# A change to a kernel

A Trainium2 kernel in raw Bass. Each change is traced through the code before it is run; then its result is given, and at the end why.

## The inputs

From the reference program:

~~~python
D_MODEL = 1024
BATCH = 1
SEQ = 512
DEPTH = 1
DEC_BATCH = 8
DEC_SEQ = 4
PAST_LEN = 2048
PAGE_SIZE = 128
SSM_WIDTH = D_MODEL // 2
SSM_GROUP = 16
SSM_GROUPS = SSM_WIDTH // SSM_GROUP
SSM_STATE = 64
NSA_HEADS = 8
HEAD_DIM = 64
NSA_WIDTH = NSA_HEADS * HEAD_DIM
NSA_KV = 2
NSA_REP = NSA_HEADS // NSA_KV
KV_WIDTH = NSA_KV * HEAD_DIM
BLK = 64
N_SEL = 16
WINDOW = 512
Q_CHUNK = 64
ROT_DIM = HEAD_DIM // 4
ROPE_THETA = 500000.0
MEM_LEN = 256
X_HEADS = 4
X_HEAD_DIM = 128
X_WIDTH = X_HEADS * X_HEAD_DIM
D_FF = 4 * D_MODEL
N_IN = SSM_WIDTH + NSA_WIDTH + 6 * KV_WIDTH + 3 * NSA_HEADS + 2 * D_MODEL
EPS = 1e-6
NEG_INF = -1e30
FORCE_SCORE = 1e4
F32 = jnp.float32
kernel_name = 'hybrid_s5_nsa_decode_step'
~~~

The reference program's inputs, by name, type and shape:

~~~text
x_prompt: float32 [1, 512, 1024]
x_sample: float32 [8, 4, 1024]
cache_nsa_kv: float32 [1, 160, 128, 4, 2, 64]
cache_win_kv: float32 [1, 8, 512, 2, 2, 64]
state_ssm: float32 [1, 8, 32, 64, 2]
cache_mem_kv: float32 [1, 8, 256, 2, 4, 128]
page_table: int32 [8, 16]
mem_prompt: float32 [1, 256, 1024]
g_mix_pre: float32 [1, 1024]
w_in: float32 [1, 1024, 3864]
ssm_lam_re: float32 [1, 32, 64]
ssm_lam_im: float32 [1, 32, 64]
ssm_log_dt: float32 [1, 32]
ssm_b_re: float32 [1, 32, 64, 16]
ssm_b_im: float32 [1, 32, 64, 16]
ssm_c_re: float32 [1, 32, 16, 64]
ssm_c_im: float32 [1, 32, 16, 64]
ssm_d: float32 [1, 512]
w_glu: float32 [1, 512, 512]
b_glu: float32 [1, 512]
cmp_pe_k: float32 [1, 64, 64]
w_cmpk1: float32 [1, 4096, 64]
w_cmpk2: float32 [1, 64, 64]
cmp_pe_v: float32 [1, 64, 64]
w_cmpv1: float32 [1, 4096, 64]
w_cmpv2: float32 [1, 64, 64]
w_br_ssm: float32 [1, 512, 1024]
w_br_nsa: float32 [1, 512, 1024]
w_out: float32 [1, 1024, 1024]
g_mix_post: float32 [1, 1024]
g_x_pre: float32 [1, 1024]
g_mem: float32 [1, 1024]
w_xq: float32 [1, 1024, 512]
w_xk: float32 [1, 1024, 512]
w_xv: float32 [1, 1024, 512]
w_xo: float32 [1, 512, 1024]
g_x_post: float32 [1, 1024]
g_mlp_pre: float32 [1, 1024]
w_up: float32 [1, 1024, 4096]
w_down: float32 [1, 4096, 1024]
g_mlp_post: float32 [1, 1024]
~~~

## The kernel

This version passes the check below. Parts that the changes do not touch are left out, as marked.

~~~python
import math
from contextlib import ExitStack
import numpy as np
import concourse.bass as bass
from concourse import mybir
F32 = mybir.dt.float32
F32R = mybir.dt.float32r
I32 = mybir.dt.int32
ALU = mybir.AluOpType
ACT = mybir.ActivationFunctionType
AX = mybir.AxisListType
P = 128
D = 1024
KD = D // P
TP, DB, DQ = 512, 8, 4
TS = DB * DQ
TOK = TP + TS
HALF = TOK // 2
NT = 5
PAST, PAGE = 2048, 128
PAGES = PAST // PAGE
NPOOL = 160
G_SSM, C_SSM, S_SSM = 32, 16, 64
GP = G_SSM // 2
# ... lines 25 to 27 left out
YROWS = NCH + DB
NH, HD, NKV, REP = 8, 64, 2, 4
# ... lines 30 to 62 left out
    half = 8
# ... lines 64 to 91 left out
def hybrid_decoder_layer(nc, A, O):
# ... lines 93 to 97 left out
    with ctx:
        sems = {}
        def sem(name):
            if name not in sems:
                sems[name] = ctx.enter_context(nc.semaphore(name))
            return sems[name]
# ... lines 104 to 117 left out
        def place(cols, at=None):
            if at is None:
                at = top[0]
# ... lines 121 to 129 left out
        actT = place(KD * TOK).rearrange("p (k t) -> p k t", k=KD)
# ... lines 131 to 133 left out
        kvt = place(NT * 768).rearrange("p (t c) -> p t c", t=NT)
        qT = place(REP * TOK).rearrange("p (r t) -> p r t", r=REP)
        kT = place(2 * TOK).rearrange("p (b t) -> p b t", b=2)
        gtk = place(NT * 24).rearrange("p (t c) -> p t c", t=NT)
        hz = place(2 * 2 * 68 * 2).rearrange("p (v g n h) -> p v g n h", v=2, g=2, n=68)
        kcT = place(272)
        STAGE0 = top[0]
        vc = place(DB * P).rearrange("p (b c) -> p b c", b=DB)
        vcp = place(P)
# ... lines 143 to 146 left out
        nsaT = place(4 * TOK).rearrange("p (k t) -> p k t", k=4)
        R = top[0]
        def C(name):
            o, n = _C[name]
            return consts[:, o:o + n]
        ident = C("ident")
# ... lines 153 to 157 left out
        psum = ctx.enter_context(nc.psum_tensor("banks", [P, 8, 512], F32))
        def bank(b, cols=512, at=0, rows=P):
            return psum[0:rows, b, at:at + cols]
# ... lines 161 to 213 left out
        CU = 4
# ... lines 215 to 229 left out
        pe_rows = place(2 * HD, R + 8992).rearrange("p (v d) -> p v d", v=2)
        cbias = sm(2)
        p_sb = place(2048, R).rearrange("p (s g c) -> p s g c", s=2, g=2)
        pT = place(2048, R + 2048).rearrange("p (s g c) -> p s g c", s=2, g=2)
        nmx = place(64, R + 4096)
        rsum = place(64, R + 4160)
        pscale = place(64, R + 4224)
        pc_s = place(256, R + 8736)
        kc_bd = kcT[:, 256:272]
        v_bd = p_sb[0:64, 0, 0, :].rearrange("p (r c) -> p r c", r=REP)
        pcT = p_sb[0:64, 0, 1, :]
# ... lines 241 to 264 left out
        HA, HB = slice(0, TP // 2), slice(TP // 2, TOK)
        NA, NB = TP // 2, TOK - TP // 2
# ... lines 267 to 353 left out
        def bn_parts(c0, n, k0=0):
# ... lines 355 to 399 left out
        unit = {name: i for i, name in enumerate(units)}
# ... lines 401 to 431 left out
        def split_freed(n):
# ... lines 433 to 435 left out
            if kind == "gate":
                return sem("lin_done"), unit["gate", 15] + 1
# ... lines 438 to 440 left out
        def freed(i):
# ... lines 442 to 444 left out
            if kind in ("bs", "bn", "bs+bn"):
                name = {("bs", 0): ("bsA", 3), ("bn", 0): ("bnA", 3), ("bs", 1): ("bsB", 7), ("bn", 1): ("bnB", 7),
                        ("bs", 2): ("bsB", 3), ("bn", 2): ("bnB", 3), ("bs+bn", 0): ("bnB", 5)}[kind, c]
                return (sem("late_mm"), late_at[name] + 1) if name in late_at else (sem("lin_done"), GATES + branch_at[name] + 1)
            per = 4 if kind == "glu" else 2
            return sem("lin_done"), unit[(kind, min(per * c + per - 1, 14) if kind == "in" else per * c + per - 1)] + 1
# ... lines 451 to 454 left out
        square_at = {name: i for i, name in enumerate(squares)}
# ... lines 456 to 464 left out
        proj_at = {name: i for i, name in enumerate(projs)}
# ... lines 466 to 469 left out
        def sample_head(h):
            b0 = pair_bank(("SO", 0))
            return psum[:, b0:b0 + 2, h * P:(h + 1) * P].rearrange("p s (j r) -> p s j r", r=32)[:, :, :, h * DQ:(h + 1) * DQ]
        def half_of(half):
            return (HA, NA) if half == "A" else (HB, NB)
        outs_done = sem("outputs_stored")
        n_out = [0]
        STEPS = 4 * 4 * 4
        def h_tiles(t):
            p = HID_AT[t % 16]
            return hid0[:, p:p + 2, :]
        def store(eng, dst, src):
            eng.dma_start(dst, src).then_inc(outs_done, 16)
# ... lines 483 to 495 stand in the diff
                "vecs_T lam_T h0_T c_T lags_mm lags_T z_mm hfin_T "
                "kx_T so2_T y2_sq",
            "vector":
                "quarters_ready gains_ready half_angles lam_ready lam_out h0_out c_out bp_ready lags_ready roped "
                "q_roped h_ready hfin_ready ssm_states k_rows ssm_read v_rows "
                "pc_shifted pc_ready v_copied blocks_ready prompt_attn_done qbd_ready mn_lo act_lo qz_ready sp_max "
                "sp_ready y2_var",
            "scalar":
                "dt_ready sines lgs_out gtk_ready z_out pc_exp mn_hi act_hi spT_out",
            "gpsimd":
                "x_zeroed ones_set mhalf_set eps_set kc_zeroed zrow_set UM_padded w1a_zeroed w1b_zeroed qbd_zeroed qz_zeroed",
        }
        step_of = {n: (f"{e}_steps_done", i + 1) for e, names in once.items() for i, n in enumerate(names.split())}
        signalled = {}
        def step(name):
            return sem(step_of[name][0]), step_of[name][1]
        def signal(ins, name, n=1):
            if name in step_of:
                s, at = step_of[name]
                assert signalled.get(s, 0) == at - 1, (name, signalled)
                signalled[s] = at
                ins.then_inc(sem(s), 1)
            else:
                ins.then_inc(sem(name), n)
# ... lines 520 to 525 left out
            def wait(self):
                self.eng.wait_ge(self.sem, self.n)
# ... lines 528 to 541 left out
        def raw_pages(eng, j, known, first, last, arrived):
            if j == 2 or j == 3:
                eng.wait_ge(*step("h_ready"))
            elif j in (0, 1, 6):
                eng.wait_ge(*freed(index[(("gate", 4), ("gate", 5), ("glu", 0))[(0, 1, 6).index(j)]]))
# ... lines 547 to 555 left out
        def relay(eng, copy, j, half):
            u, k, slot = j // 4, j % 4, raw_slot(j)
            eng.wait_ge(sem(f"rows_in_{slot}"), 16 + 16 * SP_PAGES * raw_loads(j))
            eng.wait_ge(sem(f"more_rows_in_{slot}"), 16 * (PAGES - SP_PAGES) * raw_loads(j))
# ... lines 560 to 563 left out
        def sel_pages(eng, gg, kc, known):
# ... lines 565 to 570 left out
            else:
                eng.wait_ge(sem("cmp_done"), 2 * CU - (kc == 2))
# ... lines 573 to 582 left out
        def _(sp):
            nxt = [0]
            def weights(n=1):
                for _ in range(n):
# ... lines 587 to 590 left out
                    for dst, src in chunks[i][1]:
                        sp.dma_start(dst, src).then_inc(w_sem[i % RING], 16)
# ... lines 593 to 595 left out
            sp.dma_start(ident, A["consts"][:, 0:P]).then_inc(sem("ident_in"), 16)
# ... lines 597 to 629 left out
            def store_gate(m):
                sp.wait_ge(sem("lin_out"), 2 * (unit[("gate", m)] + 1))
# ... lines 632 to 660 left out
                            sp.dma_start(w2[h * 64:h * 64 + 64, v, :], A[name][0]).then_inc(sem("w2_in"), 16)
# ... lines 662 to 691 left out
            for m in EARLY:
                for g_, toks in ((gA, HA), (gB, HB)):
                    sp.dma_start(g_[m // 8][m % 8], gate_dram[(m - 6) * P:(m - 5) * P, toks]).then_inc(sem("gates_in"), 16)
# ... lines 695 to 742 left out
        def _(pool):
# ... lines 744 to 756 left out
            pool.wait_ge(sem("lin_out"), 2 * (unit[("in", 3)] + 1))
# ... lines 758 to 766 left out
            for dst, src in ((kv_prompt[0, 0].rearrange("(t p) z g d -> p t (z g d)", p=P), kvt[:, 0:4, 0:512]),
                             (kv_sample[0].rearrange("b q z g d -> (b q) (z g d)"), kvt[0:TS, 4, 0:512]),
                             (win_prompt[0, 0].rearrange("(t p) z g d -> p t (z g d)", p=P), kvt[:, 0:4, 512:768])):
                pool.dma_start(dst, src).then_inc(sem("kv_stored"), 16)
            for_b = win_sample[0].rearrange("b n z g d -> b n (z g d)")
            pool.dma_start(for_b[:, WIN - DQ:WIN, :], kvt[0:TS, 4, 512:768]).then_inc(sem("kv_stored"), 16)
# ... lines 773 to 795 left out
            for gg in range(NG2):
                sel_pages(pool, gg, 2, known)
                if gg == 0:
                    pool.wait_ge(sem("cmp2_mm"), CU)
# ... lines 800 to 837 left out
            pool.wait_ge(outs_done, n_out[0])
        @block.tensor
        def _(pe):
            own = Own(pe, "pe_steps")
            mm = pe.matmul
            def done_unit(name):
                return 2 * (unit[name] + 1)
            def linear(name, lhsT, rhs, K, M=P, last_of=None):
                u = unit[name]
                if u >= 2:
                    pe.wait_ge(sem("lin_out"), 2 * (u - 1))
# ... lines 849 to 858 left out
            def chunk(name, k, n):
                i = index[name]
                pe.wait_ge(w_sem[i % RING], arrived[i])
                return slot(i, k, n)
# ... lines 863 to 878 left out
            def back(m):
                M = P
                pe.wait_ge(sem("lin_out"), done_unit(("in", m)))
# ... lines 882 to 895 left out
            def gates(ms):
                for m in ms:
                    c = chunk(("gate", m // 2), KD, 256)
                    linear(("gate", m), lambda k: c[:, k, (m % 2) * P:(m % 2) * P + P], actT, KD)
# ... lines 900 to 907 left out
            for m in range(2, 15):
                c = chunk(("in", m // 2), KD, 256 if m < 14 else 24)
                if m == 14:
                    u = unit[("in", m)]
                    pe.wait_ge(sem("lin_out"), 2 * (u - 1))
# ... lines 913 to 964 left out
            pe.wait_ge(sem("lin_out"), done_unit(("gate", 6)))
# ... lines 966 to 988 left out
            for q in range(4):
                b0 = 4 + 2 * (q % 2)
                if q >= 2:
                    pe.wait_ge(sem("y_out"), 2 * (q - 1))
                if q == 3:
                    pe.wait_ge(sem("lin_out"), done_unit(("gate", 10)))
                    pe.wait_ge(*step("hfin_ready"))
                    for z in range(2):
                        pe.transpose(bank(2, P, z * P, rows=GP), hfp[:, z], ident)
                        ins = pe.transpose(bank(2, P, 256 + z * P), hfs[:, z], ident)
                    signal(ins, "hfin_T")
                for i in range(4):
                    gp = q * 4 + i
                    outs = [bank(b0 + m, P, i * P, rows=YROWS) for m in range(2)]
                    for m in range(2):
                        g = 2 * gp + m
                        mm(outs[m], UT[:, g, 0:YROWS], Tz[:, :, g * C_SSM:(g + 1) * C_SSM], start=True, stop=False)
                    for z in range(2):
                        for m in range(2):
                            ins = mm(outs[m], Z[m * 64:m * 64 + 64, z, gp, 0:YROWS], M2[m * 64:m * 64 + 64, z, gp],
# ... lines 1009 to 1011 left out
            pe.wait_ge(sem("lin_out"), done_unit(("gate", 11)))
            for n in range(8):
                if n in (0, 6):
                    pe.wait_ge(sem("y_out"), 6 + n // 3)
                if n >= 4:
                    pe.wait_ge(sem("yT_out"), n - 3)
                ct, half = n // 2, n % 2
                for j in range(4):
                    i = half * 4 + j
                    ins = pe.transpose(bank(YT_BANK[n % 4], YROWS, j * YROWS), y_sb[0:YROWS, L - 1 - i, ct * P:(ct + 1) * P],
                                       ident[0:YROWS, 0:YROWS])
                signal(ins, "yT_T")
            pe.wait_ge(*step("ssm_states"))
            c = chunk(("glu", 0), 4, 512)
            def glu_rows(m, k):
                if m == 0:
                    pe.wait_ge(sem("yT_out"), 2 * k + 2)
# ... lines 1029 to 1034 stand in the diff
                    part = d // 32
                    if d % 32 == 0:
                        pe.wait_ge(sem(f"w1_in_{part}"), 32 * (v + 1))
                        pe.wait_ge(*step(("w1a_zeroed", "w1b_zeroed")[part]))
                        pe.wait_ge(sem(f"relaid_{part}"), 4 * u + 4)
# ... lines 1040 to 1050 stand in the diff
                pe.wait_ge(sem("w2_in"), 64)
                w2v = w2[:, v, :]
                h = hz[:, u % 2]
# ... lines 1054 to 1128 stand in the diff
                    pe.wait_ge(sem("nsa_s_out"), gg)
                pe.wait_ge(*step("gtk_ready"))
                signal(mm(bank(6, 24), C("spread")[0:TS, gg * P:(gg + 1) * P], gtk[0:TS, 4, :], start=True, stop=True),
                       "gs_mm")
                pe.wait_ge(*step("qbd_ready"))
                for b in range(4):
                    ins = mm(psum[b * 32:b * 32 + 32, 7, 0:32], qbd[:, gg * 4 + b, :],
                             kcT[:, (gg * 4 + b) * 32:(gg * 4 + b) * 32 + 32], start=True, stop=True)
                signal(ins, "sc_s_mm")
                for u in range(5 + 1):
                    if u < 5:
                        kc = KC_ORDER[u]
                        for b in range(4):
# ... lines 1142 to 1148 left out
                            for i in range(4):
                                ins = pe.transpose(bank(KT_BANKS[b], P, i * P), keys_page(b, kc)[:, i, :], ident)
                            signal(ins, "k_used")
                    if u == 0:
                        pe.wait_ge(sem("pc_s_ready"), gg + 1)
                        signal(mm(bank(6, 32, 64), C("rows4"), pcs, start=True, stop=True), "imp_mm")
                    if u >= 1:
                        n4 = gg * 5 + u - 1
                        pe.wait_ge(sem("kt_out"), 4 * n4 + 4)
                        if n4 == 0:
                            pe.wait_ge(sem("lin_out"), done_unit(("gate", 0)))
                        if n4 >= 2:
                            pe.wait_ge(sem("s_out"), n4 - 1)
                        for b in range(4):
                            signal(mm(psum[b * 32:b * 32 + 32, 2 + n4 % 2, :], qbd[:, gg * 4 + b, :],
# ... lines 1164 to 1216 left out
                if gg == 0:
                    gates(range(2, 5))
                    pe.wait_ge(sem("lin_out"), done_unit(("gate", 4)))
# ... lines 1220 to 1244 left out
            for m in (14, 15):
                u = unit["gate", m]
                pe.wait_ge(sem("lin_out"), 2 * (u - 1))
# ... lines 1248 to 1254 left out
            def branch(name, m, b):
                kind, half = name[:2], name[2]
                toks, N = half_of(half)
                if half == "B" and m in (4, 5):
                    c, k0, c0 = chunk(("bs+bn", 0), KD, 256), 4 * (kind == "bn"), (m - 4) * P
                else:
                    c, k0, c0 = chunk((kind, 2 if half == "B" and m < 4 else m // 4), 4, 512), 0, m % 4 * P
# ... lines 1262 to 1265 left out
            for v in range(BR0):
                if v in (0, 2):
                    pe.wait_ge(sem("lin_out"), 2 * (GATES - 1 + v // 2))
# ... lines 1269 to 1303 left out
            def out_unit(half, m):
                toks, N = half_of(half)
                if m == 0:
                    pe.wait_ge(sem("a_ready"), 8 if half == "A" else 16)
                linear3(("out" + half, m), split_of("out" + half, m), m % 2 * P, KD, toks, N, sem("proj_out"),
                        proj_at["out" + half, m] + 1)
            def xo_unit(half, m):
                toks, N = half_of(half)
                if m == 0:
                    pe.wait_ge(sem("oT_lo"), 2 if half == "A" else 8)
                linear3(("xo" + half, m), split_of("xo" + half, m), m % 4 * P, 4, toks, N, sem("proj_out"),
                        proj_at["xo" + half, m] + 1)
            def xq_unit(half, m):
                toks, N = half_of(half)
                if m == 0:
                    pe.wait_ge(sem("c_lo"), 2 if half == "A" else 5)
                linear3(("xq" + half, m), split_of("xq" + half, m), m % 2 * P, KD, toks, N, sem("q_out"), m + 1 + 4 * (half == "B"))
# ... lines 1321 to 1340 left out
            def keys_T(b):
                pe.wait_ge(sem(f"k_win_{b % 3}"), 16 * NG2 + 16 * (b // 3 + 1))
                b0 = pair(("K", b), sem("kxsT_out"), b + 1)
# ... lines 1344 to 1347 left out
            def sample_scores(s_):
                b0 = late_bank(("SS", s_), sem("ss_out"), s_ + 1)
# ... lines 1350 to 1356 left out
            def scores(t):
                i = t
                pe.wait_ge(sem("q_out"), 4 if t < 2 else 8)
                b0 = pair(("S", t), sem("px_exp"), 4 * i + 4)
# ... lines 1361 to 1372 left out
            def heads_out(t):
                i = t
                b0 = late_bank(("OT", t), sem("oT_lo"), i + 1)
# ... lines 1376 to 1380 left out
            def up_unit(half, m):
                toks, N = half_of(half)
# ... lines 1383 to 1385 left out
                linear3(("up" + half, m), split_of("up" + half, m), m % 2 * P, KD, toks, N, sem("up_out"), i + 1)
# ... lines 1387 to 1459 left out
            b0 = late_bank(("SPT", 0), *step("spT_out"))
# ... lines 1461 to 1464 left out
            def sample_values(s_):
                b0 = late_bank(("SPV", s_), sem("so2_out"), s_ + 1)
# ... lines 1467 to 1478 left out
            b0 = pair(("SO", 0), sem("oT_lo"), 8)
# ... lines 1480 to 1532 left out
            for t in range(NT):
# ... lines 1534 to 1538 left out
                b0 = (2, 4, 6, 0, 2)[t]
# ... lines 1540 to 1543 left out
        def _(act):
# ... lines 1545 to 1556 left out
            def take(name, f, M=P):
                u = unit[name]
                act.wait_ge(sem("lin_done"), u + 1)
                for h in range(2):
                    signal(f(h, bank(2 * (u % 2) + h, (NA, NB)[h], rows=M), (HA, HB)[h]), "lin_out")
            def by_chunk(m):
                u = unit[("in", m)]
                act.wait_ge(sem("lin_done"), u + 1)
# ... lines 1565 to 1606 left out
            for i in range(6):
                act.wait_ge(sem("qk_T"), i + 1)
                dst = qT[:, i, 0:TP] if i < 4 else kT[:, i - 4, 0:TP]
# ... lines 1610 to 1644 left out
            for i in range(NPAIR + 2):
                if i < NPAIR and i % 8 == 7:
                    cmp_gelu(i // 8)
                if i >= 2:
                    j = i - 2
                    n = (PAIRS[j][0] + 1) * P
                    act.wait_ge(sem("p_T"), j + 1)
                    if j >= 2:
                        act.wait_ge(sem("pv_done"), j - 1)
                    signal(fn(pT[:, j % 2, :, 0:n], psum[:, 4:6, 0:n], ACT.Copy), "pT_ready")
                if i < NPAIR:
                    n = (PAIRS[i][0] + 1) * P
                    act.wait_ge(sem("mx_done"), i + 1)
                    if i == 0:
                        act.wait_ge(*step("ssm_read"))
                    for g in range(2):
                        at = 2 * i + g
# ... lines 1662 to 1665 left out
                if i == SC_AT + 2:
                    act.wait_ge(*step("pc_shifted"))
# ... lines 1668 to 1722 left out
            def merged_hi(half, m):
                e, toks = merge_at[half, m], half_of(half)[0]
# ... lines 1725 to 1732 left out
            def y_take(i, half, m):
                name = (("outA", "outB"), ("xoA", "xoB"))[i][half == "B"], m
                toks, N = half_of(half)
                act.wait_ge(sem("late_mm"), late_at[name] + 1)
                signal(fn((yTA if half == "A" else yTB)[:, m, :], bank(late_at[name] % 2, N), ACT.Copy), "proj_out")
            def q_take(half, m):
                toks, N = half_of(half)
# ... lines 1740 to 1742 left out
            def y_square(i, t):
                q = NT * i + TILES.index(t)
                n = tile_rows(t)
                b0 = pair_bank((f"y{i}", t))
                square(f"y{i}", t, psum[0:n, b0:b0 + 2, :].rearrange("p b c -> p (b c)"), xj, sem("post_T"), q + 1)
# ... lines 1748 to 1754 left out
            def keys_take(b):
                b0 = pair_bank(("K", b))
# ... lines 1757 to 1765 left out
            def exp(t):
                i, b0 = t, pair_bank(("S", t))
# ... lines 1768 to 1777 left out
            def up_take(half, m):
                toks, N = half_of(half)
# ... lines 1780 to 1941 left out
        def _(dve):
            own = Own(dve, "dve_steps")
            tt, ts, stt, cp = dve.tensor_tensor, dve.tensor_scalar, dve.scalar_tensor_tensor, dve.tensor_copy
            def link(ins):
                own(ins)
                own.wait()
# ... lines 1948 to 1956 left out
            def mark(name, *wait):
                own.wait()
                if wait:
                    dve.wait_ge(*wait)
                signal(dve.nop(), name)
            def bc(ap, shape):
                return ap.to_broadcast(shape)
# ... lines 1964 to 1996 left out
            def setup():
# ... lines 1998 to 2111 left out
                qt = [pwt[:, z * GP:(z + 1) * GP] for z in range(2)]
# ... lines 2113 to 2154 left out
            for m in range(4, 15):
# ... lines 2156 to 2158 left out
                dst = token_tile(m)
# ... lines 2160 to 2223 left out
            for n in range(8):
# ... lines 2225 to 2231 left out
                dst = y_sb[0:YROWS, :, n // 2 * 128:n // 2 * 128 + 128].rearrange("p i (g m c) -> p g m i c", g=4, m=2)[:, :, n % 2]
                signal(cp(dst, src), "y_out")
            def prompt_rows(v):
# ... lines 2235 to 2239 left out
                rows = kvt[:, 0:4, v * P:(v + 1) * P].rearrange("p n (g d) -> p d n g", g=2)
                for part in range(2):
                    ds = slice(part * 32, part * 32 + 32)
                    own(cp(relaid[part][:, :, RW - 1:RW], pe_rows[:, v, ds].unsqueeze(2)))
                    ins = cp(relaid[part][:, :, RW - 9:RW - 1].rearrange("p d (n g) -> p d n g", g=2), rows[:, ds])
# ... lines 2245 to 2248 left out
            for j in RAW_ORDER[0:4]:
                for half in range(2):
                    relay(dve, cp, j, half)
            prompt_rows(0)
            for m in range(4):
                dve.wait_ge(sem("lin_out"), 2 * (unit[("glu", m)] + 1))
                ins = tt(ssmT[:, m, :], yg[:, m, :], sg[:, m, :], ALU.mult)
                if m < 3:
                    own(ins)
            signal(ins, "ssm_read")
            def cmp_take(u):
                dve.wait_ge(sem("cmp2_mm"), u + 1)
                v, s0, first = u // 2, u % 2 * 4, u % 2 == 0
                if v == 1 and first:
                    for j in range(2):
                        dve.wait_ge(sem(f"gates_out_{j}"), 16 * 3)
                if v == 0:
                    if first:
# ... lines 2267 to 2280 stand in the diff
            S4 = lambda ap: ap.rearrange("p (q h n) -> p q h n", q=4, n=8)
# ... lines 2282 to 2290 stand in the diff
                    dve.wait_ge(*step("pc_exp"))
                    link(tt(S4(pc_s), S4(pc_s), cmask("cmul"), ALU.mult))
                    link(dve.tensor_reduce(pm, S3(pc_s), AX.X, ALU.add))
                    link(ts(pm, pm, 1e-30, None, ALU.max))
                if i == SC_AT + 4:
                    link(dve.reciprocal(pm, pm))
                    for qt in range(4):
                        p4 = pscale[:, 16 + 8 * qt:24 + 8 * qt].rearrange("p (r g) -> p r g", g=2)
                        own(tt(p4, p4, gate_v[:, qt, :, :, 0], ALU.mult))
# ... lines 2300 to 2361 stand in the diff
                s = slice(g * 64, g * 64 + 64)
                for r in range(REP):
                    own(cp(qbd[s].rearrange("p b (g q r) -> p b g q r", g=2, q=DQ)[:, :, g, :, r],
                           qT[s, r, TP:TOK].rearrange("p (b q) -> p b q", q=DQ)))
            own.wait()
            mark("qbd_ready")
            for gg in range(NG2):
                dve.wait_ge(sem("gs_mm"), gg + 1)
                link(tt(gtmp.rearrange("p (h j) -> p h j", j=3), bank(6, 24).rearrange("p (h j) -> p h j", j=3),
                        bc(C("hmask").unsqueeze(2), [P, NH, 3]), ALU.mult))
                link(dve.tensor_reduce(gs[:, gg, :], gtmp.rearrange("p (h j) -> p j h", j=3), AX.X, ALU.add))
                dve.wait_ge(sem("sc_s_mm"), gg + 1)
                signal(dve.tensor_reduce(sst[:, 0:1], bank(7, 32), AX.X, ALU.max, negate=True), "pcs_max")
                dve.wait_ge(sem("pcs_exp"), gg + 1)
                link(dve.reciprocal(sst[:, 1:2], sst[:, 1:2]))
                signal(ts(pcs, pcs, sst[:, 1:2], None, ALU.mult), "pc_s_ready")
                dve.wait_ge(sem("imp_mm"), gg + 1)
                link(cp(imp, bank(6, 32, 64)))
                nc_ = NBLK - 2
                bi = bc(imp[:, 1:31].unsqueeze(1), [P, nc_, nc_])
                bj = bc(imp[:, 1:31].unsqueeze(2), [P, nc_, nc_])
                k1, k2 = (r_.rearrange("p (j i) -> p j i", j=nc_) for r_ in (rk, rk2))
                own(tt(k1, bi, bj, ALU.is_gt))
                link(tt(k2, bi, bj, ALU.is_equal))
                link(tt(rk2, rk2, C("before"), ALU.mult))
                link(tt(rk, rk, rk2, ALU.add))
                own(dve.memset(selm, 0.0))
                link(dve.tensor_reduce(selm2, k1, AX.X, ALU.add))
                link(ts(selm[:, 1:31], selm2, NSEL - 3 - 0.5, NEG, ALU.is_gt, ALU.mult))
                dve.wait_ge(sem("pc_s_ready"), gg + 1)
                signal(ts(pcs, pcs, gs[:, gg, 0:1], None, ALU.mult), "pcg_ready")
                for u, kc in enumerate(KC_ORDER):
# ... lines 2394 to 2433 left out
                for g in range(2):
                    s = slice(g * 64, g * 64 + 64)
                    src = psum[s, 7, 384:512].rearrange("p (b g q r) -> p g r b q", b=4, g=2, q=DQ)[:, g]
                    dst = nsaT[s, :, TP + gg * 16:TP + gg * 16 + 16].rearrange("p r (b q) -> p r b q", q=DQ)
# ... lines 2438 to 2493 left out
            def merged_lo(half, m):
                e, toks = merge_at[half, m], half_of(half)[0]
                dve.wait_ge(sem("a_hi"), e + 1)
                signal(tt(A_lo[:, m, toks], (gA if half == "A" else gB)[0][m], A_hi[:, m, toks].bitcast(F32), ALU.subtract), "a_ready")
            def branch_take(name, m):
                v, N = branch_at[name, m], half_of(name[2])[1]
                if v < BR0:
                    b = branch_bank(v)
                    dve.wait_ge(sem("lin_done"), GATES + v + 1)
# ... lines 2503 to 2513 left out
            dve.wait_ge(sem("lin_out"), 2 * GATES)
# ... lines 2515 to 2528 left out
            def post(i, t):
# ... lines 2530 to 2534 left out
                b0 = pair_bank((f"y{i}", t))
# ... lines 2536 to 2551 left out
            def score_max(t):
                i, b0 = t, pair_bank(("S", t))
# ... lines 2554 to 2568 left out
            def heads_lo(t, at):
                v = late_at[("OT", t)]
                dve.wait_ge(sem("oT_hi"), at)
# ... lines 2572 to 2721 left out
            for t in range(NT):
                n, b0 = tile_rows(t), (2, 4, 6, 0, 2)[t]
# ... lines 2724 to 2746 left out
~~~

## The check

Each version is built for the chip and then run in the instruction-level simulator with its race detector on. The run must end, and the outputs must be finite and agree with the reference within bounds. A version can fail by a data race, a semaphore race, a deadlock, NaN or inf, wrong values, a read of memory that it has not written, or a refusal by the build. The simulator fills memory that was never written with NaN and refuses most reads of bytes that still belong to an earlier tile.

## Change 1, to the kernel above

~~~diff
--- before.py
+++ after.py
@@ -483,13 +483,13 @@
             n_out[0] += 16
         PAIRS = [(qt, r, br) for r in range(REP) for qt in (3, 0, 2, 1) for br in range(2)]
         NPAIR = len(PAIRS)
-        CMP_STEP = (0, 10, 21, 32, 40, 48, 56, 64)
-        SC_AT = 10
-        assert PAIRS[SC_AT][0] == 0
+        BLOCK_ROWS = {11: (0, 1), 19: (2, 3)}
+        SC_AT = 18
+        assert all(PAIRS[i][0] == 0 for i in BLOCK_ROWS)
         RELAY_AT = {}
         for _u in range(1, CU):
             for _k in range(4):
-                RELAY_AT.setdefault((0, 8 * _u - 5 + _k), []).append(4 * _u + _k)
+                RELAY_AT.setdefault((0, 8 * _u - 4 + _k), []).append(4 * _u + _k)
                 RELAY_AT.setdefault((1, 8 * _u + (0, 0, 1, 2)[_k]), []).append(4 * _u + _k)
         once = {
             "tensor":
@@ -1029,6 +1029,18 @@
                 return c[:, k, m * P:(m + 1) * P]
             for m in range(4):
                 linear(("glu", m), lambda k: glu_rows(m, k), yg, 4)
+            def gate_part(m, k0, k1):
+                u = unit["gate", m]
+                if k0 == 0:
+                    pe.wait_ge(sem("lin_out"), 2 * (u - 1))
+                    pe.wait_ge(sem("p_ready"), 2 * NPAIR)
+                c, b = chunk(("gate", m // 2), KD, 256), 2 * (u % 2)
+                for k in range(k0, k1):
+                    for h, toks in enumerate((HA, HB)):
+                        ins = mm(bank(b + h, (NA, NB)[h]), c[:, k, (m % 2) * P:(m % 2) * P + P], actT[:, k, toks],
+                                 start=(k == 0), stop=(k == KD - 1))
+                if k1 == KD:
+                    signal(ins, "lin_done")
             def cmp1(u, d0, d1):
                 v, first = u // 2, u % 2 == 0
                 for d in range(d0, d1):
@@ -1040,11 +1052,17 @@
                         if first:
                             pe.wait_ge(*step(("k_rows", "v_rows")[v]))
                         if d == 0 and u:
-                            pe.wait_ge(sem("cmp_out"), u)
+                            pe.wait_ge(sem("hz_ready"), u)
                     n = RW if first else RW - 9
                     ins = mm(bank(6, n), w1[part][:, d % 32, :], relaid[part][:, d % 32, 0:n], start=(d == 0), stop=(d == HD - 1))
                     if d % 32 == 31:
                         signal(ins, "cmp_done")
+            def block_scores(i):
+                pe.wait_ge(sem("cmp_out"), 1)
+                pe.wait_ge(sem("p_ready"), 2 * (i - 1))
+                for q in BLOCK_ROWS[i]:
+                    for r in range(REP):
+                        mm(bank(2, 16, 256 + (q * REP + r) * 16), qT[:, r, q * P:(q + 1) * P], kc_bd, start=True, stop=True)
             def cmp2(u):
                 v, first = u // 2, u % 2 == 0
                 pe.wait_ge(sem("hz_ready"), u + 1)
@@ -1054,75 +1072,91 @@
                 if v == 0:
                     n = 68 if first else 64
                     for g in range(2):
-                        ins = mm(psum[g * 64:g * 64 + 64, 6, 256:256 + 2 * n], w2v, h[:, g, 0:n, :], start=True, stop=True)
+                        ins = mm(psum[g * 64:g * 64 + 64, 4, 0:2 * n], w2v, h[:, g, 0:n, :], start=True, stop=True)
                 else:
                     for b in range(4):
                         for g in range(2):
-                            ins = mm(bank(6, 64, (b * 2 + g) * 64, rows=32), h[:, g, b * PAGES:(b + 1) * PAGES, :], w2v,
+                            ins = mm(bank(4, 64, (b * 2 + g) * 64, rows=32), h[:, g, b * PAGES:(b + 1) * PAGES, :], w2v,
                                      start=True, stop=True)
                     if first:
                         pe.wait_ge(*step("v_copied"))
                         for g in range(2):
-                            ins = mm(psum[64:128, 6, g * 64:g * 64 + 64], pe_rows[:, g, :], w2v, start=True, stop=True)
+                            ins = mm(psum[64:128, 5, g * 64:g * 64 + 64], pe_rows[:, g, :], w2v, start=True, stop=True)
                 signal(ins, "cmp2_mm")
-            pe.wait_ge(sem("lin_out"), done_unit(("glu", 3)))
-            for i in range(NPAIR + 3):
-                if i < NPAIR:
-                    qt, r, br = PAIRS[i]
-                    if i >= 2:
-                        pe.wait_ge(sem("p_ready"), 2 * (i - 1))
+            def pair_scores(i):
+                qt, r, br = PAIRS[i]
+                if i >= 2:
+                    pe.wait_ge(sem("p_ready"), 2 * (i - 1))
+                for g in range(2):
+                    s = slice(g * 64, g * 64 + 64)
+                    ins = mm(bank(2 * (i % 2) + g, (qt + 1) * P), qT[s, r, qt * P:(qt + 1) * P], kT[s, br, 0:(qt + 1) * P],
+                             start=True, stop=True)
+                signal(ins, "s_done")
+            def pair_T(j):
+                qt = PAIRS[j][0]
+                if (j + 2) % 8 == 0 and j > 0:
+                    pe.wait_ge(sem("cmp_out"), (j + 2) // 8)
+                pe.wait_ge(sem("p_scaled"), j + 1)
+                if j >= 1:
+                    pe.wait_ge(sem("pT_ready"), j)
+                for g in range(2):
+                    for kt in range(qt + 1):
+                        ins = pe.transpose(bank(4 + g, P, kt * P), p_sb[:, j % 2, g, kt * P:(kt + 1) * P], ident)
+                signal(ins, "p_T")
+            def pair_values(j):
+                qt, r, br = PAIRS[j]
+                pe.wait_ge(sem("pT_ready"), j + 1)
+                if br == 0 and j:
+                    pe.wait_ge(sem("o_taken"), j // 2)
+                vcol = (384, 640)[br]
+                for kt in range(qt + 1):
                     for g in range(2):
-                        s = slice(g * 64, g * 64 + 64)
-                        ins = mm(bank(2 * (i % 2) + g, (qt + 1) * P), qT[s, r, qt * P:(qt + 1) * P], kT[s, br, 0:(qt + 1) * P],
-                                 start=True, stop=True)
-                    if i == SC_AT:
-                        pe.wait_ge(sem("cmp_out"), 1)
-                        for q in range(4):
-                            for r_ in range(REP):
-                                ins = mm(bank(2 * (i % 2), 16, 256 + (q * REP + r_) * 16), qT[:, r_, q * P:(q + 1) * P], kc_bd,
-                                         start=True, stop=True)
-                    signal(ins, "s_done")
-                if 2 <= i < NPAIR + 2:
-                    j = i - 2
-                    qt = PAIRS[j][0]
-                    pe.wait_ge(sem("p_scaled"), j + 1)
-                    if j >= 1:
-                        pe.wait_ge(sem("pT_ready"), j)
-                    for g in range(2):
-                        for kt in range(qt + 1):
-                            ins = pe.transpose(bank(4 + g, P, kt * P), p_sb[:, j % 2, g, kt * P:(kt + 1) * P], ident)
-                    signal(ins, "p_T")
-                if i >= 3:
-                    j = i - 3
-                    qt, r, br = PAIRS[j]
-                    pe.wait_ge(sem("pT_ready"), j + 1)
-                    if br == 0 and j:
-                        pe.wait_ge(sem("o_taken"), j // 2)
-                    vcol = (384, 640)[br]
-                    for kt in range(qt + 1):
-                        for g in range(2):
-                            ins = mm(psum[g * 64:g * 64 + 64, 7, 0:P], kvt[:, kt, vcol + g * 64:vcol + g * 64 + 64],
-                                     pT[:, j % 2, g, kt * P:(kt + 1) * P], start=(br == 0 and kt == 0), stop=(br == 1 and kt == qt))
-                    signal(ins, "pv_done")
-                if i < 8 * CU:
-                    u, k = i // 8, i % 8
-                    if k < 7:
-                        cmp1(u, CMP_STEP[k], CMP_STEP[k + 1])
-                    else:
-                        cmp2(u)
-                if i == NPAIR:
-                    pe.wait_ge(sem("cmp_out"), CU)
-                    pe.wait_ge(*step("pc_ready"))
-                    for q in range(4):
-                        ins = pe.transpose(bank(6, P, q * P, rows=64), pc_s[:, q * 64:(q + 1) * 64], ident)
-                    signal(ins, "pc_T")
-            pe.wait_ge(*step("blocks_ready"))
-            pe.wait_ge(sem("o_taken"), NPAIR // 2)
-            for q in range(4):
+                        ins = mm(psum[g * 64:g * 64 + 64, 7, 0:P], kvt[:, kt, vcol + g * 64:vcol + g * 64 + 64],
+                                 pT[:, j % 2, g, kt * P:(kt + 1) * P], start=(br == 0 and kt == 0), stop=(br == 1 and kt == qt))
+                signal(ins, "pv_done")
+            def block_values(q):
                 for r in range(REP):
                     ins = mm(bank(4 + q, P, r * P), v_bd[:, r, :], pcT[:, q * P:(q + 1) * P], start=True, stop=True)
                 signal(ins, "pv_done")
-            gates((0,))
+            pe.wait_ge(sem("lin_out"), done_unit(("glu", 3)))
+            pair_scores(0)
+            pair_scores(1)
+            cmp1(0, 0, 16)
+            for e in range(2, NPAIR, 2):
+                u, k = e // 8, e % 8
+                pair_scores(e)
+                if e >= 4:
+                    pair_values(e - 3)
+                if k == 0:
+                    cmp2(u - 1)
+                    cmp1(u, 0, 8)
+                pair_T(e - 2)
+                cmp1(u, 8 * k if k else 8, 8 * k + 16)
+                pair_T(e - 1)
+                if e + 1 in BLOCK_ROWS:
+                    block_scores(e + 1)
+                pair_values(e - 2)
+                pair_scores(e + 1)
+            pair_values(NPAIR - 3)
+            cmp2(CU - 1)
+            pe.wait_ge(sem("hz_ready"), CU)
+            pe.wait_ge(*step("pc_ready"))
+            for q in range(4):
+                ins = pe.transpose(bank(6, P, q * P, rows=64), pc_s[:, q * 64:(q + 1) * 64], ident)
+            signal(ins, "pc_T")
+            pair_T(NPAIR - 2)
+            gate_part(0, 0, 4)
+            pair_T(NPAIR - 1)
+            pair_values(NPAIR - 2)
+            pe.wait_ge(*step("blocks_ready"))
+            block_values(2)
+            pair_values(NPAIR - 1)
+            pe.wait_ge(sem("pT_ready"), NPAIR)
+            block_values(0)
+            block_values(1)
+            pe.wait_ge(sem("o_taken"), NPAIR // 2)
+            block_values(3)
+            gate_part(0, 4, 8)
             pe.wait_ge(*step("prompt_attn_done"))
             for gg in range(NG2):
                 if gg:
@@ -2267,14 +2301,14 @@
                         dve.wait_ge(*step("kc_zeroed"))
                         for g in range(2):
                             s = slice(g * 64, g * 64 + 64)
-                            own(cp(kc_bd[s, g * 8:g * 8 + 8], psum[s, 6, 256 + 128:256 + 136]))
+                            own(cp(kc_bd[s, g * 8:g * 8 + 8], psum[s, 4, 128:136]))
                         own.wait()
-                    signal(cp(kcT[:, s0 * 32:s0 * 32 + 128], bank(6, P, 256)), "cmp_out")
+                    signal(cp(kcT[:, s0 * 32:s0 * 32 + 128], bank(4, P)), "cmp_out")
                 else:
                     if first:
-                        own(cp(vcp[0:64, :], psum[64:128, 6, 0:P]))
+                        own(cp(vcp[0:64, :], psum[64:128, 5, 0:P]))
                         own.wait()
-                    signal(cp(vc[0:32, s0:s0 + 4, :].rearrange("p b c -> p (b c)"), bank(6, rows=32)), "cmp_out")
+                    signal(cp(vc[0:32, s0:s0 + 4, :].rearrange("p b c -> p (b c)"), bank(4, rows=32)), "cmp_out")
             dve.wait_ge(*step("gtk_ready"))
             gate_v = gtk.rearrange("p t (g r j) -> p t r g j", g=2, r=REP)
             S3 = lambda ap: ap.rearrange("p (h n) -> p h n", n=8)
@@ -2282,9 +2316,13 @@
             cmask = lambda n: bc(C(n).rearrange("p (q n) -> p q n", q=4).unsqueeze(2), [P, 4, 8, 8])
             pm = pscale[:, 16:48]
             def block_scores(i):
-                if i == SC_AT:
-                    link(tt(S4(pc_s), S4(bank(2 * (i % 2), 256, 256)), cmask("cadd"), ALU.add))
+                if i in BLOCK_ROWS:
+                    q0 = BLOCK_ROWS[i][0]
+                    half = lambda ap: ap.rearrange("p (q h n) -> p q h n", q=2, n=8)
+                    own(tt(half(pc_s[:, q0 * 64:q0 * 64 + 128]), half(bank(2, 128, 256 + q0 * 64)),
+                           bc(C("cadd").rearrange("p (q n) -> p q n", q=4)[:, q0:q0 + 2].unsqueeze(2), [P, 2, 8, 8]), ALU.add))
                 if i == SC_AT + 1:
+                    own.wait()
                     link(dve.tensor_reduce(pm, S3(pc_s), AX.X, ALU.max))
                     signal(tt(S3(pc_s), S3(pc_s), bc(pm.unsqueeze(2), [P, 32, 8]), ALU.subtract), "pc_shifted")
                 if i == SC_AT + 3:
@@ -2300,62 +2338,72 @@
                     own.wait()
                 if i == SC_AT + 5:
                     signal(tt(S3(pc_s), S3(pc_s), bc(pm.unsqueeze(2), [P, 32, 8]), ALU.mult), "pc_ready")
-            for i in range(NPAIR + 3):
-                if i < NPAIR:
-                    qt = PAIRS[i][0]
-                    n, b0 = (qt + 1) * P, 2 * (i % 2)
-                    dve.wait_ge(sem("s_done"), i + 1)
-                    block_scores(i)
-                    diag = psum[:, b0:b0 + 2, qt * P:(qt + 1) * P]
-                    link(tt(diag, diag, bc(C("causal").unsqueeze(1), [P, 2, P]), ALU.add))
-                    signal(dve.tensor_reduce(nmx[:, 2 * i:2 * i + 2], psum[:, b0:b0 + 2, 0:n], AX.X, ALU.max, negate=True),
-                           "mx_done")
-                if 1 <= i < NPAIR + 1:
-                    j = i - 1
-                    qt, r, br = PAIRS[j]
-                    sc = pscale[:, j % 2 * 2:j % 2 * 2 + 2]
-                    dve.wait_ge(sem("p_ready"), 2 * i)
-                    link(dve.reciprocal(sc, rsum[:, 2 * j:2 * j + 2]))
-                    link(tt(sc, sc, gate_v[:, qt, r, :, br + 1], ALU.mult))
-                    for g in range(2):
-                        p = p_sb[:, j % 2, g, 0:(qt + 1) * P]
-                        ins = ts(p, p, sc[:, g:g + 1], None, ALU.mult)
-                        if g == 0:
-                            own(ins)
-                    own.wait()
-                    signal(ins, "p_scaled")
-                if i >= 3:
-                    j = i - 3
-                    qt, r, br = PAIRS[j]
-                    if br:
-                        dve.wait_ge(sem("pv_done"), j + 1)
-                        if j == 1:
-                            dve.wait_ge(outs_done, n_out[0])
-                        signal(cp(nsaT[:, r, qt * P:(qt + 1) * P], bank(7, P)), "o_taken")
-                if i % 8 == 7 and i < NPAIR:
-                    if i // 8 == 2:
-                        dve.wait_ge(sem("hz_ready"), 3)
-                        signal(cp(pe_rows.rearrange("p g (h n) -> p g h n", n=8),
-                                  bc(hz[:, 0, :, 64:68, :].rearrange("p g n h -> p g (n h)").unsqueeze(2), [P, 2, NH, 8])), "v_copied")
-                    cmp_take(i // 8)
+            def pair_max(i):
+                qt = PAIRS[i][0]
+                n, b0 = (qt + 1) * P, 2 * (i % 2)
+                dve.wait_ge(sem("s_done"), i + 1)
+                block_scores(i)
+                diag = psum[:, b0:b0 + 2, qt * P:(qt + 1) * P]
+                link(tt(diag, diag, bc(C("causal").unsqueeze(1), [P, 2, P]), ALU.add))
+                signal(dve.tensor_reduce(nmx[:, 2 * i:2 * i + 2], psum[:, b0:b0 + 2, 0:n], AX.X, ALU.max, negate=True), "mx_done")
+            def pair_scale(j):
+                qt, r, br = PAIRS[j]
+                sc = pscale[:, j % 2 * 2:j % 2 * 2 + 2]
+                dve.wait_ge(sem("p_ready"), 2 * j + 2)
+                link(dve.reciprocal(sc, rsum[:, 2 * j:2 * j + 2]))
+                link(tt(sc, sc, gate_v[:, qt, r, :, br + 1], ALU.mult))
+                for g in range(2):
+                    p = p_sb[:, j % 2, g, 0:(qt + 1) * P]
+                    ins = ts(p, p, sc[:, g:g + 1], None, ALU.mult)
+                    if g == 0:
+                        own(ins)
+                own.wait()
+                signal(ins, "p_scaled")
+            def pair_out(j, at):
+                qt, r, br = PAIRS[j]
+                dve.wait_ge(sem("pv_done"), at)
+                if j == 1:
+                    dve.wait_ge(outs_done, n_out[0])
+                signal(cp(nsaT[:, r, qt * P:(qt + 1) * P], bank(7, P)), "o_taken")
+            def block_add(q, at):
+                dve.wait_ge(sem("pv_done"), at)
+                dst = nsaT[:, :, q * P:(q + 1) * P]
+                own(tt(dst, dst, bank(4 + q).rearrange("p (r t) -> p r t", r=REP), ALU.add))
+            for i in range(NPAIR):
+                if i % 2 == 0:
+                    pair_max(i)
+                    if i % 8 == 0 and i:
+                        cmp_take(i // 8 - 1)
+                if i >= 1:
+                    pair_scale(i - 1)
+                if i % 2 == 0 and i >= 4:
+                    pair_out(i - 3, i - 2)
+                if i % 2:
+                    pair_max(i)
+                if i == 23:
+                    dve.wait_ge(sem("hz_ready"), 3)
+                    signal(cp(pe_rows.rearrange("p g (h n) -> p g h n", n=8),
+                              bc(hz[:, 0, :, 64:68, :].rearrange("p g n h -> p g (n h)").unsqueeze(2), [P, 2, NH, 8])), "v_copied")
                 for j in RELAY_AT.get((0, i), ()):
                     relay(dve, cp, j, 0)
                 if i == 9:
                     prompt_rows(1)
-                if i == NPAIR + 1:
-                    dve.wait_ge(sem("p_T"), NPAIR)
-                    m3 = C("vmask")[0:64].rearrange("p (r g) -> p r g", g=2)
-                    own(tt(v_bd.rearrange("p r (g d) -> p r g d", g=2),
-                           bc(vcp[0:64].rearrange("p (g d) -> p g d", g=2).unsqueeze(1), [64, REP, 2, HD]),
-                           bc(m3.unsqueeze(3), [64, REP, 2, HD]), ALU.mult))
-                    dve.wait_ge(sem("pc_T"), 1)
-                    own(cp(pcT, bank(6, rows=64)))
-                    mark("blocks_ready")
+            cmp_take(CU - 1)
+            pair_out(NPAIR - 3, NPAIR - 2)
+            pair_scale(NPAIR - 1)
+            dve.wait_ge(sem("p_T"), NPAIR - 1)
+            m3 = C("vmask")[0:64].rearrange("p (r g) -> p r g", g=2)
+            own(tt(v_bd.rearrange("p r (g d) -> p r g d", g=2),
+                   bc(vcp[0:64].rearrange("p (g d) -> p g d", g=2).unsqueeze(1), [64, REP, 2, HD]),
+                   bc(m3.unsqueeze(3), [64, REP, 2, HD]), ALU.mult))
+            dve.wait_ge(sem("pc_T"), 1)
+            own(cp(pcT, bank(6, rows=64)))
+            mark("blocks_ready")
+            block_add(2, NPAIR)
+            pair_out(NPAIR - 1, NPAIR + 1)
             dve.wait_ge(sem("o_taken"), NPAIR // 2)
-            for q in range(4):
-                dve.wait_ge(sem("pv_done"), NPAIR + 1 + q)
-                dst = nsaT[:, :, q * P:(q + 1) * P]
-                own(tt(dst, dst, bank(4 + q).rearrange("p (r t) -> p r t", r=REP), ALU.add))
+            for n, q in enumerate((0, 1, 3)):
+                block_add(q, NPAIR + 2 + n)
             mark("prompt_attn_done")
             dve.wait_ge(*step("qbd_zeroed"))
             for g in range(2):
~~~

### Trace

**Step 1. The hunks, in order.**
- Constants: `BLOCK_ROWS = {11: (0, 1), 19: (2, 3)}`, `SC_AT` 10→18, half-0 `RELAY_AT` one trip later, `CMP_STEP` gone.
- PE: new `gate_part` (banks `2*(u%2)`, +1; `lin_done`).
- PE: `cmp1` waits `hz_ready` u instead of `cmp_out` u; new `block_scores` (bank 2, columns 256–511).
- PE: `cmp2` moves from bank 6 to banks 4 and 5.
- PE: the 35-trip loop becomes functions, a two-pair loop over e and a tail; block values are reordered to 2, 0, 1, 3.
- DVE: `cmp_take` reads banks 4/5; block scores arrive in two halves.
- DVE: the pair loop is rearranged, with a tail using `pv_done` thresholds 32 to 36.

**Step 2. Block-score indices.** Each r contributes qt 3,3,0,0,2,2,1,1, so pairs 11 and 19 both have qt=0 and the assert holds. Both are odd, so they use banks 2 and 3, columns 0–127. The PE writes `256 + (q * REP + r) * 16`: q 0,1 fill 256–383 and q 2,3 fill 384–511. The DVE reads `bank(2, 128, 256 + q0 * 64)`, the same ranges. The `cadd` slice broadcasts to [P,2,8,8], matching `half`. There is one PSUM input, as the Trainium skill's PSUM page requires.

**Step 3. Is bank 2 free when block scores are written?** `block_scores(11)` waits `p_ready` 20, meaning exps through pair 9, the previous user; those exps followed `mx_done`, so the DVE has finished too. `pair_scores(11)` starts a group in bank 2, clearing written-bits but not data; block scores are complete single matmuls. The DVE waits `s_done` 12, signalled by a later PE matmul, and matmuls complete in program order by the Trainium skill's TensorE page. Pair 19 repeats this with `p_ready` 36. `kc_bd` is covered by `cmp_out` 1. Nothing is exposed here.

**Step 4. The pc_s chain.** At i=11 the first half is written; at i=19 the second, then `own.wait()` precedes the max. `pc_shifted` is at 19, the ACT wait at 20, the `pc_exp` wait at 21, `pc_ready` at 23. `signal` asserts the order `v_rows pc_shifted pc_ready v_copied blocks_ready`. Emission gives `prompt_rows(1)` at i=9, then 19, then `pair_max(23)` before the `v_copied` copy in that trip. The assertion is met.

**Step 5. Can cmp2 overwrite transposes still being copied from banks 4/5?** At e=8 the last transpose issued is pair 5. `pair_values(5)` precedes `cmp2(0)` and waits `pT_ready` 6, so ACT has finished copying pair 5. At e=16, 24 and in the tail, pairs 13, 21 and 29 play the same part.

**Step 6. Can the next transpose overwrite cmp2 output?** `pair_T(6)` has (6+2)%8=0 and waits `cmp_out` 1; pairs 14, 22 and 30 wait 2, 3 and 4. `cmp_out` rides on the last DVE copy, after an `own.wait()` for the bank-5 `vcp` copy and the `kc_bd` copies. Columns 128–135 lie within 2n=136. This hazard closes.

**Step 7. Bank 6 and hz.** `cmp1(u)` now waits `hz_ready` u. Its former second occupant, cmp2, has left the bank, so the gelu is the reader to clear; its body is left out, but `cmp2(u-1)` already relies on `hz_ready` u. Slot 0 of `hz` is rewritten by gelu(2), which needs cmp1(2), issued after cmp2(0). In the d loop, cmp1 covers 0–16, 16–32, 32–48, 48–64 for u=0, and 0–8, 8–16 and the same later blocks for u=1..3.

**Step 8. Does the loop deadlock at a middle trip, e=8?** PE: `pair_scores(8)` needs `p_ready` 14. `pair_values(5)` needs `pT_ready` 6, from ACT i=7, whose gelu(0) needs cmp1(0), finished at e=6. cmp2(0) then feeds DVE i=8: `pair_max(8)` has `s_done` 9, then `cmp_take(0)`. `cmp1(1,0,8)` needs `relaid_0` 8, from DVE trips 4–7. `pair_T(6)` uses DVE i=7; `pair_T(7)` uses `pair_scale(7)` at i=8. `pair_values(6)` needs `o_taken` 3, from `pair_out(5, 6)` after `pv_done` 6. `pair_scores(9)` ends the trip. There is no cycle.

**Step 9. First trips and relay.** At e=2, `pair_T(0)` uses `pair_scale(0)` at DVE i=1, and `pair_values(0)` has no `o_taken` wait. At e=4 `pair_values(1)` precedes DVE `pair_out(1, 2)`. Half-1 relays at trips 8, 8, 9, 10 serve cmp1(1) from d=32 at e=12. The inner relay waits are left out. At i=23 `v_copied` needs only gelu(2), whose cmp1 ends at e=22; `cmp2(2)` at e=24 waits for it.

**Step 10. Tail transposes.** `pc_T` writes bank 6 after `hz_ready` 4, so gelu(3) has finished reading. `pair_T(30)` gets `cmp_out` 4 from `cmp_take(CU - 1)`, whose `cmp2_mm` 4 is already issued. ACT i=32 copies pair 30 with `pv_done` 29, and i=33 copies pair 31 with `pv_done` 30, reached by `pair_values(29)`. Both proceed.

**Step 11. Does gate_part break an open accumulation?** It waits `p_ready` 64, so all score banks are released, and uses 0/1 or 2/3. Until its second part the PE writes only banks 4–7, so no start clears its bits. `lin_done` is raised once, on the last matmul. SP's wait order for the chunk is left out.

**Step 12. v_bd and pcT over p_sb.** Both occupy slot 0, last read by pair 30's transposes. The DVE waits `p_T` 31, which is pair 30; pair 31 lives in slot 1. The lower threshold suffices.

**Step 13. Tail counts.** `pv_done`: pair 30→31, block 2→32, pair 31→33, blocks 0, 1, 3→34, 35, 36. The DVE waits 32, 33, 34, 35, 36 in matching order. Block 2 writes bank 6 after `blocks_ready`, hence after the `pcT` copy. Blocks 0/1 write banks 4/5 after `pT_ready` 32; block 3 writes bank 7 after `o_taken` 16.

**Step 14. Does early block_add(2) read nsaT stale?** The Trainium skill's VectorE page warns that DVE order alone does not secure a read after write. The last qt=2 writer is `pair_out(29)`. `pair_values(30)` waits `o_taken` 15, and block 2's `pv_done` 32 follows on the PE, so the DVE wait orders the write transitively. `pair_out(31)` writes qt=1, and block 1 is added only after `o_taken` 16.

**Step 15. Weighing.** No printed line yields a fault. The riskiest new access is cmp2 sharing banks 4/5, closed before by `pT_ready` in `pair_values(e - 3)` and after by the `cmp_out` wait in `pair_T`. Remaining doubt sits in the omitted relay, gelu and SP lines. The forecast is a pass.

Verdict before the run: it passes the check (chance of passing: 83 in 100).

### Result

The version passed the check. It also gave the right result on a Trainium2 chip.

## Why change 1 passed

A near version failed with a data race:

~~~text
PsumBankConflict: PSUM bank conflict (core 0): DVE READ(banks) and the earlier PE WRITE(banks) both use PSUM bank 7, partitions 0-31, and nothing orders them: the earlier instruction is PE instruction #918 and engine DVE is only synchronized with PE instructions through #917.
Prior Instruction I-6687 :  PE Matmult wait:S[w2_in]>=64 out=[dt.float32@banks_set+3840:[[4096, 64], [1, 136]]] in=[dt.float32@arena_set+20396:[[35932, 128], [1, 136]], dt.float32@upper_set+16704:[[16968, 128], [1, 64]]] start_tensor_calc=True stop_tensor_calc=True tile_size=(128, 64) tile_position=(0, 0) 
[cut]
~~~

From that version to this one (the hunks that bear on the fault; 9 others are left out):

~~~diff
--- before.py
+++ after.py
@@ -1074,14 +1073,14 @@
                     n = 68 if first else 64
                     for g in range(2):
-                        ins = mm(psum[g * 64:g * 64 + 64, 7, 256:256 + 2 * n], w2v, h[:, g, 0:n, :], start=True, stop=True)
+                        ins = mm(psum[g * 64:g * 64 + 64, 4, 0:2 * n], w2v, h[:, g, 0:n, :], start=True, stop=True)
                 else:
                     for b in range(4):
                         for g in range(2):
-                            ins = mm(psum[b // 2 * 32:b // 2 * 32 + 32, 7, 256 + (b % 2 * 2 + g) * 64:320 + (b % 2 * 2 + g) * 64],
-                                     h[:, g, b * PAGES:(b + 1) * PAGES, :], w2v, start=True, stop=True)
+                            ins = mm(bank(4, 64, (b * 2 + g) * 64, rows=32), h[:, g, b * PAGES:(b + 1) * PAGES, :], w2v,
+                                     start=True, stop=True)
                     if first:
                         pe.wait_ge(*step("v_copied"))
                         for g in range(2):
-                            ins = mm(psum[64:128, 7, 256 + g * 64:320 + g * 64], pe_rows[:, g, :], w2v, start=True, stop=True)
+                            ins = mm(psum[64:128, 5, g * 64:g * 64 + 64], pe_rows[:, g, :], w2v, start=True, stop=True)
                 signal(ins, "cmp2_mm")
             def pair_scores(i):
@@ -1096,4 +1095,6 @@
             def pair_T(j):
                 qt = PAIRS[j][0]
+                if (j + 2) % 8 == 0 and j > 0:
+                    pe.wait_ge(sem("cmp_out"), (j + 2) // 8)
                 pe.wait_ge(sem("p_scaled"), j + 1)
                 if j >= 1:
@@ -2298,16 +2302,12 @@
                         for g in range(2):
                             s = slice(g * 64, g * 64 + 64)
-                            own(cp(kc_bd[s, g * 8:g * 8 + 8], psum[s, 7, 256 + 128:256 + 136]))
+                            own(cp(kc_bd[s, g * 8:g * 8 + 8], psum[s, 4, 128:136]))
                         own.wait()
-                    signal(cp(kcT[:, s0 * 32:s0 * 32 + 128], bank(7, P, 256)), "cmp_out")
+                    signal(cp(kcT[:, s0 * 32:s0 * 32 + 128], bank(4, P)), "cmp_out")
                 else:
                     if first:
-                        own(cp(vcp[0:64, :], psum[64:128, 7, 256:384]))
-                    for b in (0, 2):
-                        ins = cp(vc[0:32, s0 + b:s0 + b + 2, :].rearrange("p b c -> p (b c)"), psum[b * 16:b * 16 + 32, 7, 256:512])
-                        if b == 0:
-                            own(ins)
-                    own.wait()
-                    signal(ins, "cmp_out")
+                        own(cp(vcp[0:64, :], psum[64:128, 5, 0:P]))
+                        own.wait()
+                    signal(cp(vc[0:32, s0:s0 + 4, :].rearrange("p b c -> p (b c)"), bank(4, rows=32)), "cmp_out")
             dve.wait_ge(*step("gtk_ready"))
             gate_v = gtk.rearrange("p t (g r j) -> p t r g j", g=2, r=REP)
@@ -2367,4 +2373,6 @@
                 if i % 2 == 0:
                     pair_max(i)
+                    if i % 8 == 0 and i:
+                        cmp_take(i // 8 - 1)
                 if i >= 1:
                     pair_scale(i - 1)
~~~

The easiest place to break is cmp2, whose result now shares PSUM with other traffic. For u = 0 and 1 this version writes it to `psum[g * 64:g * 64 + 64, 4, 0:2 * n]`. At e=8 `pair_values(5)` waits `pT_ready` 6 first, so ACT has finished copying pair 5 out of banks 4 and 5. Afterwards `pe.wait_ge(sem("cmp_out"), (j + 2) // 8)` holds `pair_T(6)` until the DVE has read the result.

The near version put cmp2 in bank 7, columns 256 on, beside the attention output in columns 0 to 127. The message's write is `banks_set+3840`, which is 7 × 512 + 256, with 136 columns: that is cmp2(0), g = 0. PE was known to the DVE only through #917, likely the last matmul of `pair_values(5)`, and #918 is the cmp2 matmul. The read is likely `pair_out(5, 6)`, which copies `bank(7, P)` after `pv_done` 6; nothing made cmp2(0) wait for that copy.

The rule comes from the message and the Trainium skill's PSUM page: engines must be ordered by bank and quadrant, not by column. In this version, from pair 2 on, a pair or prompt-block write to bank 7 that follows a read waits for `o_taken`.

The trace in hindsight. The forecast was right. Steps 5 and 6 decided it: they name both closing waits, and the recount gives the same pairs, 5, 13, 21, 29 before and 6, 14, 22, 30 after. Step 8 already had the `o_taken` 3 wait that guards bank 7. The `pv_done` thresholds 32 to 36 in step 13 and the 15 `o_taken` counts in step 14 also recount correctly. Steps 7, 9 and 11 leaned on left-out gelu, relay and SP lines; the pass settles those doubts for the simulator, and the chip gave the right result.

To carry over. When a matmul result is moved into a PSUM bank that another engine reads, check for a wait that orders that reader before the write and the result's own reader before the next write. Disjoint columns of one bank and quadrant do not replace the wait.
